# A change to a kernel

A Trainium2 kernel in raw Bass. Each change is traced through the code before it is run; then its result is given, and at the end why.

## The inputs

From the reference program:

~~~python
D_MODEL = 1024
BATCH = 1
SEQ = 128
DEPTH = 4
DEC_BATCH = 1
DEC_SEQ = 128
PAST_LEN = 128
GRID_W = 64
N_MIXERS = 3
N_DN = (DEPTH + 2) // 3
N_SC = (DEPTH + 1) // 3
N_NA = DEPTH // 3
N_DENSE = (DEPTH + 1) // 2
N_MOE = DEPTH // 2
DN_DK = 128
DN_DV = 128
DN_HEADS = D_MODEL // DN_DK
DN_CONV = 3
DN_CHUNK = 64
SC_CONV = 3
NA_HD = 64
NA_HEADS = D_MODEL // NA_HD
WIN_H = 8
WIN_W = 16
NA_QB = WIN_W
NA_KB = 2 * WIN_W
D_FF = 2816
N_EXPERTS = 8
TOP_K = 2
D_FF_EXPERT = 1408
EPS = 1e-6
NEG_INF = -1e30
kernel_name = "hybrid_diffusion_trunk_step"
~~~

The reference program's inputs, by name, type and shape:

~~~text
x_prompt: float32 [1, 128, 1024]
x_sample: float32 [1, 128, 1024]
state_dn: float32 [1, 2, 2, 8, 128, 128]
cache_na_k: float32 [1, 1, 16, 128, 64]
cache_na_v: float32 [1, 1, 16, 128, 64]
c: float32 [1, 1024]
c_ctx: float32 [1024]
ada_w: float32 [4, 1024, 6144]
ada_b: float32 [4, 6144]
norm_mix: float32 [4, 1024]
norm_ffn: float32 [4, 1024]
dn_w_in: float32 [2, 1024, 4096]
dn_w_ab: float32 [2, 1024, 32]
dn_conv: float32 [2, 3, 3072]
dn_a_log: float32 [2, 2, 8]
dn_dt_bias: float32 [2, 2, 8]
dn_norm: float32 [2, 128]
dn_w_out: float32 [2, 1024, 1024]
sc_w_in: float32 [1, 1024, 3072]
sc_conv: float32 [1, 3, 1024]
sc_w_out: float32 [1, 1024, 1024]
na_w_qkv: float32 [1, 1024, 3072]
na_q_norm: float32 [1, 64]
na_k_norm: float32 [1, 64]
na_rpb: float32 [1, 16, 15, 31]
na_w_out: float32 [1, 1024, 1024]
ff_w_gu: float32 [2, 1024, 5632]
ff_w_down: float32 [2, 2816, 1024]
moe_router: float32 [2, 1024, 8]
moe_w_gu: float32 [2, 8, 1024, 2816]
moe_w_down: float32 [2, 8, 1408, 1024]
~~~

## The kernel

This version passes the check below. Parts that the changes do not touch are left out, as marked.

~~~python
from contextlib import ExitStack
import numpy as np
import concourse.bass as bass
from concourse import mybir
ALU = mybir.AluOpType
ACT = mybir.ActivationFunctionType
AX = mybir.AxisListType
F32 = mybir.dt.float32
P = 128
DM = 1024
KC = DM // P
T = 128
NT = 2 * T
# ... lines 14 to 17 left out
DFF, DFE, NE, TOP_K = 2816, 1408, 8, 2
# ... lines 19 to 22 left out
SLOTS = 11
SLOT = 3072
# ... lines 25 to 27 left out
C_ID, C_ONE, C_TF, C_TB, C_BLK, C_NAM, C_LEV = 0, 128, 256, 384, 512, 640, 768
C_RK = C_LEV + LEV * 2 * P
NCONST = C_RK + NE * NE
def shape_constants():
# ... lines 32 to 47 left out
    c[:, C_RK:] = (np.arange(NE)[:, None] > np.arange(NE)[None, :]).reshape(-1)
    return c
# ... lines 50 to 56 stand in the diff
            for _ in range(n):
                while ptr in held:
                    ptr = (ptr + 1) % SLOTS
                landed[ptr] += 16 * dmas
                self.slot.append(ptr)
                self.before.append(holder[ptr])
                self.arrived.append(landed[ptr])
                holder[ptr] = ("unit", len(self.slot) - 1)
                ptr = (ptr + 1) % SLOTS
        for l in range(DEPTH):
            f = {}
            if KIND[l] != "sc":
# ... lines 69 to 75 stand in the diff
            if KIND[l] != "sc":
                for s in held:
                    holder[s] = ("scratch", k)
# ... lines 79 to 85 stand in the diff
def trunk(nc, a, outs):
    y_p, y_s, new_dn, new_k, new_v = outs
    with ExitStack() as ctx:
        def sb(name, shape):
            return ctx.enter_context(nc.sbuf_tensor(name, shape, F32))
        def sem(name):
            return ctx.enter_context(nc.semaphore(name))
        ring = sb("ring", [P, SLOTS, SLOT])
        xT = sb("xT", [P, KC, NT])
        hT = sb("hT", [P, KC, NT])
        cst = sb("cst", [P, NCONST])
        par = sb("par", [P, 9, P])
        mod = sb("mod", [P, 6 * KC, 2])
# ... lines 99 to 102 left out
        work = sb("work", [P, 10240])
        wab = sb("wab", [P, KC, 32])
        rout = sb("rout", [P, KC, NE])
        arow = sb("arow", [P, 32])
        sm = sb("sm", [P, 24, 32])
        ps = ctx.enter_context(nc.psum_tensor("ps", [P, 8, 512], F32))
        rpad = nc.dram_tensor("rpb_rows", (NH * 3, GRID_W * 127), F32, kind="Internal").ap()
        ident = cst[:, C_ID:C_ID + P]
        ones = cst[:, C_ONE:C_ONE + P]
        tri = [cst[:, C_TF:C_TF + P], cst[:, C_TB:C_TB + P]]
# ... lines 113 to 118 left out
        def wk(off, *dims):
            n = int(np.prod(dims))
            assert off + n <= 10240
            v = work[:, off:off + n]
            if len(dims) == 1:
                return v
            names = "abcd"[:len(dims)]
            return v.rearrange("p (%s) -> p %s" % (" ".join(names), " ".join(names)),
                               **dict(zip(names, dims)))
        def scratch(l, off, *dims):
# ... lines 129 to 136 left out
        mixT = wk(0, KC, NT)
        W1, W2, W3, W4 = 2048, 4096, 6144, 8192
        xtok = wk(0, 2, DM)
# ... lines 140 to 148 stand in the diff
        qT, kT, zT = wk(W1, KC, NT), wk(W2, KC, NT), wk(W3, KC, NT)
        vtok = wk(W4, H, 2, P)
        ktok = hT[:, 0:4, :].rearrange("p a b -> p (a b)").rearrange("p (h n) -> p h n", h=H)
# ... lines 152 to 154 left out
        slot_in = [sem(f"slot_in{i}") for i in range(SLOTS)]
        consts_in, x_in, par_in = sem("consts_in"), sem("x_in"), sem("par_in")
        small_in = sem("small_in")
        s0_in, ctx_in, rpb_in, rpb_rows, bias_in = (sem("s0_in"), sem("ctx_in"), sem("rpb_in"),
                                                    sem("rpb_rows"), sem("bias_in"))
        state_out = [sem("state_out0"), sem("state_out1")]
        kv_out, y_out = sem("kv_out"), sem("y_out")
# ... lines 162 to 183 stand in the diff
        SL0 = {0: 0, 3: 12}
        L20 = {0: 0, 2: 12, 3: 20}
# ... lines 186 to 192 stand in the diff
            return 3 if j >= 3 else {0: 2, 1: 2, 2: 5}[j]
        def nth(hd, k):
# ... lines 195 to 197 left out
        def sv(i, *dims):
            n = int(np.prod(dims))
            v = sm[:, i, 0:n]
            if len(dims) == 1:
                return v
            names = "abcd"[:len(dims)]
            return v.rearrange("p (%s) -> p %s" % (" ".join(names), " ".join(names)),
                               **dict(zip(names, dims)))
        DTB, EXPA, U_, BCP, MAX0, AU, EX, LN1, EB, G_, B1, BETA, GC, TG, EG, KD, NEG_EG, BKD = range(18)
        LG, CMB, MX4, GQ = 18, 19, 20, 21
# ... lines 208 to 225 left out
        def pair(t, w):
            return t[:, 2 * w:2 * w + 2, :].rearrange("p c n -> p (c n)")
        block = ctx.enter_context(nc.Block())
        @block.sync
        def _(sp):
# ... lines 231 to 241 stand in the diff
                    sp.wait_ge(kv_out, 32)
                else:
                    sp.wait_ge(d_mix, 4 if m == 0 else 12)
                    for out in state_out:
                        sp.wait_ge(out, 64 if m == 0 else 128)
            def panel(n, w, n0, width):
                slot_free(n)
# ... lines 249 to 260 stand in the diff
                    panel(f["ada"] + i, a["ada_w"][l], 384 * i, 384)
                w_in, w_out = {"dn": (a["dn_w_in"][l // 3], a["dn_w_out"][l // 3]),
# ... lines 263 to 268 left out
                    panel(f["out"] + i, w_out, 256 * i, 256)
                n0 = f["ffn"]
# ... lines 271 to 295 stand in the diff
            sp.wait_ge(y_out, 32)
        @block.gpsimd
        def _(po):
            def rows(k, r0, src):
                po.dma_start(prow[r0:r0 + src.shape[0], k, 0:src.shape[1]], src).then_inc(par_in, 16)
# ... lines 301 to 310 left out
            for half in range(2):
                for r, nm in enumerate(("na_q_norm", "na_k_norm")):
                    po.dma_start(prow[r:r + 1, 6, half * HD:(half + 1) * HD], a[nm]).then_inc(par_in, 16)
            rows(8, 0, a["c_ctx"].rearrange("(n p) -> n p", p=P))
            rows(8, 8, a["c"][0].rearrange("(n p) -> n p", p=P))
            def dn_small(j):
                po.dma_start(wab[:], a["dn_w_ab"][j].rearrange("(k p) n -> p k n", p=P)).then_inc(small_in, 16)
                po.dma_start(arow[0:1, 0:16], a["dn_a_log"][j:j + 1].rearrange("o d h -> o (d h)")) \
                    .then_inc(small_in, 16)
                po.dma_start(arow[0:1, 16:32], a["dn_dt_bias"][j:j + 1].rearrange("o d h -> o (d h)")) \
# ... lines 321 to 327 stand in the diff
                        .then_inc(s0_in, 16)
                for h in range(H):
                    po.wait_ge(a_o, H * i + h + 1)
# ... lines 331 to 333 left out
            po.memset(rpb_sb[0:48, :], 0.0).then_inc(o_z, 1)
            po.wait_ge(o_z, 1)
# ... lines 336 to 338 left out
            po.wait_ge(rpb_in, 16 * NH)
            po.dma_start(rpad.rearrange("r (c u) -> r c u", u=127),
                         rpb_sb[0:48, None, :].to_broadcast([48, GRID_W, 127])).then_inc(rpb_rows, 16)
            dn_states(0)
            po.dma_start(rout[:], a["moe_router"][0].rearrange("(k p) n -> p k n", p=P)).then_inc(small_in, 16)
            po.wait_ge(d_mix, 8)
            po.wait_ge(rpb_rows, 16)
            for r in range(2):
                for r2 in range(2):
                    src = bass.AP(rpad.tensor, (r2 - r + 1) * GRID_W * 127 + 63,
# ... lines 349 to 355 stand in the diff
            po.wait_ge(d_vt, VT0[2] + 2)
            po.dma_start(new_v[0, 0].rearrange("h t d -> t h d"),
                         na_vtok[:, 0, :].rearrange("p (h d) -> p h d", h=NH)).then_inc(kv_out, 16)
            po.wait_ge(d_kt, KT0[2] + 2)
            po.dma_start(new_k[0, 0].rearrange("h t d -> t h d"),
                         ktok_na.rearrange("p (h d) -> p h d", h=NH)).then_inc(kv_out, 16)
            po.wait_ge(kv_out, 32)
            dn_small(1)
            dn_states(3)
            po.dma_start(rout[:], a["moe_router"][1].rearrange("(k p) n -> p k n", p=P)).then_inc(small_in, 16)
            for out in state_out:
                po.wait_ge(out, 8 * H * len(DN_LAYERS))
        @block.tensor
        def _(pe):
            def mm(out, lhsT, rhs, start=True, stop=True, **kw):
                return pe.matmul(out, lhsT, rhs, start=start, stop=stop, **kw)
            def arrive(n):
                pe.wait_ge(slot_in[PLAN.slot[n]], PLAN.arrived[n])
# ... lines 374 to 498 left out
                    def f(h, p, hd, X, Y, Z):
                        if lev == 0:
                            pe.wait_ge(d_qd, hd + 1)
                            pe.wait_ge(a_qe, hd + 1)
                        else:
                            pe.wait_ge(d_u, nth(hd, lev - 1))
                        for c, d, g in combos():
                            ins = pe.transpose(cols(X, c), UU(l, p)[:, c, :], ident)
                        ins.then_inc(p_t, 1)
                    return f
                def s_m(lev):
                    def f(h, p, hd, X, Y, Z):
                        pe.wait_ge(a_t, nth(hd, lev - 1))
                        for c, d, g in combos():
                            ins = mm(cols(X, c), AT(l, p)[:, c, :], TT(l, p)[:, c, :])
                        ins.then_inc(p_m, 1)
                    return f
                def s_mu(lev):
                    def f(h, p, hd, X, Y, Z):
                        pe.wait_ge(d_m, nth(hd, lev - 1))
                        for c, d, g in combos():
                            ins = mm(cols(Y, c), MM(l, p)[:, c, :], UU(l, p)[:, c, :])
                        ins.then_inc(p_mu, 1)
# ... lines 522 to 574 left out
            def attention(l):
# ... lines 576 to 639 left out
                for j in range(KC):
                    if j + 1 < KC:
# ... lines 642 to 669 stand in the diff
                    if not first or j >= 3:
                        pe.wait_ge(d_act, it * SLOTS + (c0 + j - last_in(j) + 1))
                    w = ring[:, PLAN.slot[n], 0:2 * KC * P].rearrange("p (v k n) -> p v k n", v=2, k=KC)
                    for v in range(2):
                        for k in range(KC):
                            if first and j == 0 and v == 0:
                                pe.wait_ge(d_h, 8 * (2 * l + 1) + k + 1)
                                pe.wait_ge(a_h, 8 * (2 * l + 1) + k + 1)
                            ins = mm(ps[:, FB[j % 3], v * NT:(v + 1) * NT], w[:, v, k, :], hT[:, k, :],
                                     k == 0, k == KC - 1)
# ... lines 680 to 687 stand in the diff
                                 act_s[:, j % 3, :], start and k % 2 == 0, stop, skip_group_check=True)
                    return ins.then_inc(unit_done, 1)
                gate_up(0, 0, True)
# ... lines 691 to 700 left out
            for l in range(DEPTH):
                ada(l)
                norm(2 * l)
# ... lines 704 to 710 stand in the diff
                    g, ch = m // 2, 4 * (m % 2) + c
                    ins = pe.transpose(ps[:, [0, 1, 6, 7][m], c * P:(c + 1) * P], xT[:, ch, g * P:(g + 1) * P], ident)
                ins.then_inc(p_fin, 1)
        @block.scalar
        def _(act):
            chained = [0]
            def link(ins):
                chained[0] += 1
                ins.then_inc(a_chain, 1)
                act.wait_ge(a_chain, chained[0])
            def f(out, in_, fn, **kw):
                return act.activation(out, in_, fn, **kw)
# ... lines 723 to 726 left out
            f(csil[:].rearrange("p g k -> p (g k)"), par[:, 8, 0:16], ACT.Silu).then_inc(a_pro, 1)
            def norm(s):
                for half in range(2):
                    if s > 0:
                        act.wait_ge(d_x, 4 * s - 2 + 2 * half)
                    else:
                        act.wait_ge(d_pro, 6)
                    f(hT[:, 4 * half:4 * half + 4, :], xT[:, 4 * half:4 * half + 4, :], ACT.Square).then_inc(a_sq, 1)
                act.wait_ge(p_ss, s + 1)
                link(f(rstd[:], ps[:, 7, 0:NT], ACT.Ln, scale=1.0 / DM, bias=eps[:, 0:1]))
                f(rstd[:], rstd[:], ACT.Exp, scale=-0.5).then_inc(a_rs, 1)
# ... lines 738 to 824 left out
            def attention(l):
                u = PLAN.first[l]["in"]
                dest = [pair(t, w) for t in (qT, kT, mixT) for w in range(4)]
                for w in range(12):
                    act.wait_ge(unit_done, u + w + 1)
                    f(dest[w], ps[:, w % 2, :], ACT.Copy).then_inc(a_pj, 1)
# ... lines 831 to 849 left out
                def after(j):
                    p = j % 2
                    act.wait_ge(p_pt, j + 1)
                    f(PT(p)[:, 0, :], ps[:, 4, 0:384], ACT.Copy).then_inc(a_pt, 1)
                    act.wait_ge(p_av, j + 1)
                    f(mixT[:, j, :], ps[:, 6 + p, 0:NT], ACT.Copy).then_inc(a_mix, 1)
                soft(0)
                for j in range(KC):
                    expo(j)
# ... lines 859 to 874 stand in the diff
                        act.wait_ge(d_act, it * SLOTS + (c0 + j - last_in(j) + 1))
# ... lines 876 to 889 stand in the diff
            def link(ins):
                chained[0] += 1
                ins.then_inc(d_chain, 1)
                dve.wait_ge(d_chain, chained[0])
            tt, ts, stt, cp = dve.tensor_tensor, dve.tensor_scalar, dve.scalar_tensor_tensor, dve.tensor_copy
            dve.memset(eps[:], EPS)
            for b in range(4):
                dve.wait_ge(p_pro, b + 1)
                cp(pair(xT, b), ps[:, 2 + b, :]).then_inc(d_pro, 1)
# ... lines 899 to 904 left out
            ts(sv(GQ, 2)[:, 0:1], ones[:, 0:1], float(HD) ** -0.5, None, ALU.mult).then_inc(d_pro, 2)
            def modulation(l):
                dve.wait_ge(d_x, 8 * l)
                for i in range(17):
                    if i < 16:
                        dve.wait_ge(unit_done, PLAN.first[l]["ada"] + i + 1)
                        if i >= 2:
                            dve.wait_ge(p_at, 16 * l + i - 1)
                        cp(ada_rows[:, i % 2, :], ps[:, i % 2, 0:384]).then_inc(d_ae, 1)
# ... lines 914 to 936 left out
            def residual(b, bank, col):
# ... lines 938 to 942 left out
                ins.then_inc(d_x, 1)
            def out_proj(l):
                for i in range(4):
                    dve.wait_ge(unit_done, PLAN.first[l]["out"] + i + 1)
# ... lines 947 to 953 left out
            def conv2(ys, xs, ws):
                def v(t):
                    return t.rearrange("p (g n) -> p g n", g=2)
                for tap, first in ((1, True), (0, False), (2, False)):
# ... lines 958 to 963 left out
                    if tap != 2:
                        link(ins)
                return ins
            def bc(x, d, n):
# ... lines 968 to 974 stand in the diff
                    ins = dve.memset(CB(l, b)[:, :, :, 129:130], 0.0)
                ins.then_inc(d_conv, 1)
# ... lines 977 to 990 left out
                ts(sv(MAX0, 32), sv(U_, 32), 0.0, None, ALU.max).then_inc(d_gate, 1)
                dve.wait_ge(rpb_rows, 16)
                for m in range(4):
                    dve.wait_ge(p_vt, VT0[l] + m + 1)
                    cp(vtok[:, 2 * m:2 * m + 2].rearrange("p h g n -> p (h g n)"), ps[:, 4 + m % 2, :]).then_inc(d_vt, 1)
                for w in range(8):
                    t = pair(qT if w < 4 else kT, w % 4)
                    dve.wait_ge(a_l2r, L20[l] + w + 1)
                    stt(t, t, float(P) ** -0.5 if w < 4 else 1.0, RS(l, w % 2), ALU.mult, ALU.mult).then_inc(d_l2, 1)
# ... lines 1000 to 1015 left out
                def col(k, d, g, h):
                    n = (2 * d + g) * H + h
                    return sv(k, 32)[:, n:n + 1]
# ... lines 1019 to 1050 left out
                    def f(h, p, hd, X, Y, Z):
                        dve.wait_ge(p_m, nth(hd, lev - 1))
                        halves(ps4(X), level(lev), MM(l, p), ALU.mult).then_inc(d_m, 1)
                    return f
                def s_u(lev):
                    def f(h, p, hd, X, Y, Z):
                        dve.wait_ge(p_mu, nth(hd, lev - 1))
                        tt(UU(l, p), UU(l, p), ps4(Y), ALU.subtract).then_inc(d_u, 1)
# ... lines 1059 to 1112 left out
            def attention(l):
# ... lines 1114 to 1122 left out
                for w in range(8):
                    t = pair(qT if w < 4 else kT, w % 4)
                    dve.wait_ge(a_l2r, L20[l] + w + 1)
                    stt(t, t, sv(GQ, 2)[:, 1:2] if w < 4 else par[:, 6, 1:2], RS(l, w % 2),
                        ALU.mult, ALU.mult).then_inc(d_l2, 1)
                for m in range(2):
                    dve.wait_ge(p_kt, KT0[l] + m + 1)
                    cp(ktok_na[:, 512 * m:512 * m + 512], ps[:, 4 + m, :]).then_inc(d_kt, 1)
                def local(j):
# ... lines 1132 to 1138 left out
                    mx = sv(MX4, 32)[:, 8 * p:8 * p + 4]
                    dve.tensor_reduce(mx[:, 0:2], SS(p)[:, :, 0:2 * P], AX.X, ALU.max)
                    link(dve.tensor_reduce(mx[:, 2:4], SS(p)[:, :, 2 * P:3 * P], AX.X, ALU.max))
                    ts(mx, mx, -1.0, None, ALU.mult).then_inc(d_max, 1)
# ... lines 1143 to 1153 left out
                for j in range(KC):
                    if j + 1 < KC:
                        local(j + 1)
# ... lines 1157 to 1167 stand in the diff
                tt(rk[:, 0], other, own, ALU.is_gt)
                link(tt(rk[:, 1], other, own, ALU.is_equal))
                lower = cst[:, C_RK:C_RK + 64].rearrange("p (e f) -> p e f", e=NE)
                for g in range(2):
# ... lines 1172 to 1204 stand in the diff
                    for j in range(SLOTS):
                        unit(it, j, False)
                dve.wait_ge(unit_done, PLAN.first[l]["ffn"] + SLOTS * revs)
                for b in range(4):
                    residual(b, 2 + b, 40)
            for l in range(DEPTH):
                modulation(l)
                norm(2 * l)
# ... lines 1213 to 1219 stand in the diff
_INS = ["x_prompt", "x_sample", "state_dn", "cache_na_k", "cache_na_v", "c", "c_ctx", "ada_w", "ada_b",
# ... lines 1221 to 1237 left out
~~~

## The check

Each version is built for the chip and then run in the instruction-level simulator with its race detector on. The run must end, and the outputs must be finite and agree with the reference within bounds. A version can fail by a data race, a semaphore race, a deadlock, NaN or inf, wrong values, a read of memory that it has not written, or a refusal by the build. The simulator fills memory that was never written with NaN and refuses most reads of bytes that still belong to an earlier tile.

## Change 1, to the kernel above

~~~diff
--- before.py
+++ after.py
@@ -50,7 +50,7 @@
 class Plan:
     def __init__(self):
         self.first, self.slot, self.before, self.arrived = [], [], [], []
-        self.scratch, self.scratch_before = {}, {}
+        self.scratch, self.scratch_before, self.moe_slot, self.moe_before = {}, {}, {}, {}
         holder, landed, ptr, held, k = [None] * SLOTS, [0] * SLOTS, 0, [], 0
         def add(n, dmas):
             nonlocal ptr
@@ -69,7 +69,9 @@
                 s0 = ptr if ptr + SCR <= SLOTS else 0
                 held = list(range(s0, s0 + SCR))
                 self.scratch[l] = s0
-                self.scratch_before[l] = max([holder[s][1] for s in held if holder[s]], default=None)
+                kinds = [holder[x] for x in held if holder[x]]
+                self.scratch_before[l] = ("moe" if any(k == "moe" for k, _ in kinds) else
+                                          max([m for _, m in kinds], default=None))
             for name, n, d in (("ada", 16, 1), ("in", {"dn": 16, "sc": 12, "na": 12}[KIND[l]], 1), ("out", 4, 1)):
                 f[name] = len(self.slot)
                 add(n, d)
@@ -79,7 +81,13 @@
                 k += 1
             held = []
             f["ffn"] = len(self.slot)
-            add(SLOTS * (2 if l % 2 == 0 else NE), 3)
+            if l % 2 == 0:
+                add(SLOTS * (DFF // DFE), 3)
+            else:
+                self.moe_slot[l] = [(ptr + j) % SLOTS for j in range(SLOTS)]
+                self.moe_before[l] = [holder[x] for x in self.moe_slot[l]]
+                for j, x in enumerate(self.moe_slot[l]):
+                    holder[x] = ("moe", j)
             self.first.append(f)
 PLAN = Plan()
 DN_LAYERS = [l for l in range(DEPTH) if KIND[l] == "dn"]
@@ -140,9 +148,18 @@
         prow = wk(2048, 9, P)
         gate_s = wk(W1, 3, NT)
         act_s = wk(W1 + 768, 3, NT)
-        rk = wk(W1 + 1536, 2, 2, NE * NE).rearrange("p a b (e f) -> p a b e f", e=NE)
-        comb_b = wk(W2, NE, NT)
         ada_rows = wk(W2, 2, 384)
+        h_tok = wk(0, 2, DM)
+        xg = wk(2048, KC, P)
+        y_sum = wk(3072, KC, NT)
+        y_e = wk(5120, DM)
+        G_sel, G_cmb = wk(6144, 2, P), wk(6400, 2, P)
+        S_cmb = wk(6656, NT)
+        mg_s, ma_s, ma_T = wk(6912, 2, P), wk(7168, 2, P), wk(7424, 2, P)
+        iota = wk(7680, P)
+        slotv, combv = wk(7808, 2, 2 * NE + 1), wk(7842, 2, 2 * NE + 1)
+        rk = wk(7876, 2, 2, NE * NE).rearrange("p a b (e f) -> p a b e f", e=NE)
+        rounds = wk(8132, 1).bitcast(mybir.dt.int32)
         sc_b, sc_c = wk(W1, 2, 2, NT), wk(W1 + 1024, 2, 2, NT)
         sc_cu = wk(W2, 2, 2, 2, 130)
         sc_y = wk(W3, 2, 2, NT)
@@ -162,22 +179,27 @@
         unit_done = sem("unit_done")
         p_pro, p_ss, p_gu, p_ab, p_at = (sem("p_" + n) for n in ("pro", "ss", "gu", "ab", "at"))
         d_ae, d_ar = sem("d_ae"), sem("d_ar")
-        p_l2, p_vt, p_kt, p_ct, p_rt, p_cb, p_fin = (sem("p_" + n) for n in ("l2", "vt", "kt", "ct", "rt", "cb", "fin"))
+        p_l2, p_vt, p_kt, p_ct, p_fin = (sem("p_" + n) for n in ("l2", "vt", "kt", "ct", "fin"))
         p_kk, p_m, p_mu, p_t, p_ks, p_y, p_z, p_tz, p_o = (
             sem("p_" + n) for n in ("kk", "m", "mu", "t", "ks", "y", "z", "tz", "o"))
         p_s, p_pt, p_av = sem("p_s"), sem("p_pt"), sem("p_av")
         d_chain, d_pro, d_mod, d_x, d_h, d_prod, d_act, d_mix, d_conv, d_l2, d_vt, d_kt, d_ct = (
             sem("d_" + n) for n in ("chain", "pro", "mod", "x", "h", "prod", "act", "mix", "conv", "l2",
                                     "vt", "kt", "ct"))
-        d_gate, d_lg, d_comb, d_fin = sem("d_gate"), sem("d_lg"), sem("d_comb"), sem("d_fin")
+        d_gate, d_fin = sem("d_gate"), sem("d_fin")
         d_dec, d_qd, d_m, d_u, d_r0, d_y, d_z, d_v = (
             sem("d_" + n) for n in ("dec", "qd", "m", "u", "r0", "y", "z", "v"))
         d_loc, d_max, d_p, d_pt = (sem("d_" + n) for n in ("loc", "max", "p", "pt"))
         a_chain, a_pro, a_sq, a_rs, a_h, a_pj, a_sl, a_silu, a_l2sq, a_l2r, a_gate = (
             sem("a_" + n) for n in ("chain", "pro", "sq", "rs", "h", "pj", "sl", "silu", "l2sq", "l2r", "gate"))
-        a_dec, a_qe, a_t, a_o, a_lg, a_cb = (sem("a_" + n) for n in ("dec", "qe", "t", "o", "lg", "cb"))
+        a_dec, a_qe, a_t, a_o = (sem("a_" + n) for n in ("dec", "qe", "t", "o"))
         a_cp, a_exp, a_pt, a_mix = (sem("a_" + n) for n in ("cp", "exp", "pt", "mix"))
         o_z = sem("o_z")
+        moe_in = [sem(f"moe_in{x}") for x in range(SLOTS)]
+        S = {n: sem(f"m_{n}") for n in
+             ("p_gu", "p_tr", "p_down", "p_sc", "p_st", "p_ga", "p_ht", "p_rt",
+              "a_silu", "a_at", "a_y", "a_s", "a_xg", "a_ht", "a_lg",
+              "d_act", "d_y", "d_sc", "d_gc", "d_g", "d_xg", "d_ht", "d_sel", "d_np", "d_lg")}
         ctx.enter_context(nc.allow_non_contiguous_dma("weight panels and small parameters"))
         IN_UNITS = {"dn": 16, "sc": 12, "na": 12}
         PJ0 = {0: 0, 1: 16, 2: 24, 3: 36}
@@ -186,7 +208,7 @@
         VT0, KT0 = {0: 0, 2: 4, 3: 8}, {0: 0, 2: 2, 3: 4}
         MIX0 = {0: 0, 1: 4, 3: 8}
         SMALL = {0: 48, 1: 64, 3: 112}
-        FFN0 = [0, 22, 110, 132]
+        FFN0 = {0: 0, 2: 22}
         FB = [0, 1, 7]
         ROWS = [64, 64, 64, 64, 73, 24, 2, 73, 16]
         def last_in(j):
@@ -231,11 +253,15 @@
             sp.dma_start(cst[:], a["consts"]).then_inc(consts_in, 16)
             sp.dma_start(xtok[:, 0, :], a["x_prompt"][0]).then_inc(x_in, 16)
             sp.dma_start(xtok[:, 1, :], a["x_sample"][0]).then_inc(x_in, 16)
+            done = [0]
             def slot_free(n):
                 if PLAN.before[n] is None:
                     return
-                kind, m = PLAN.before[n]
-                if kind == "unit":
+                free(*PLAN.before[n])
+            def free(kind, m):
+                if kind == "moe":
+                    sp.wait_ge(S["p_down"], done[0] * SLOTS + (m - SLOTS + 1))
+                elif kind == "unit":
                     sp.wait_ge(unit_done, m + 1)
                 elif m == 1:
                     sp.wait_ge(a_mix, KC)
@@ -249,12 +275,12 @@
                 dst = ring[:, PLAN.slot[n], 0:KC * width].rearrange("p (k n) -> p k n", k=KC)
                 sp.dma_start(dst, w[:, n0:n0 + width].rearrange("(k p) n -> p k n", p=P)) \
                     .then_inc(slot_in[PLAN.slot[n]], 16)
-            def ffn_unit(s, gate, up, down):
+            def ffn_unit(s, landed, gate, up, down):
                 g = ring[:, s, 0:KC * P].rearrange("p (k n) -> p k n", k=KC)
                 v = ring[:, s, KC * P:2 * KC * P].rearrange("p (k n) -> p k n", k=KC)
-                sp.dma_start(g, gate).then_inc(slot_in[s], 16)
-                sp.dma_start(v, up).then_inc(slot_in[s], 16)
-                sp.dma_start(ring[:, s, 2 * KC * P:SLOT], down).then_inc(slot_in[s], 16)
+                sp.dma_start(g, gate).then_inc(landed, 16)
+                sp.dma_start(v, up).then_inc(landed, 16)
+                sp.dma_start(ring[:, s, 2 * KC * P:SLOT], down).then_inc(landed, 16)
             for l in range(DEPTH):
                 f = PLAN.first[l]
                 for i in range(16):
@@ -271,25 +297,37 @@
                 def dense(it, j):
                     gu, dn = a["ff_w_gu"][l // 2], a["ff_w_down"][l // 2]
                     c = it * DFE + j * P
-                    ffn_unit(PLAN.slot[n0 + j],
+                    ffn_unit(PLAN.slot[n0 + j], slot_in[PLAN.slot[n0 + j]],
                              gu[:, bass.ds(c, P)].rearrange("(k p) n -> p k n", p=P),
                              gu[:, bass.ds(c + DFF, P)].rearrange("(k p) n -> p k n", p=P),
                              dn[bass.ds(c, P), :])
                 def expert(it, j):
                     gu, dn = a["moe_w_gu"][l // 2], a["moe_w_down"][l // 2]
-                    e = bass.ds(it, 1)
-                    ffn_unit(PLAN.slot[n0 + j],
+                    e, x = bass.ds(it, 1), PLAN.moe_slot[l][j]
+                    ffn_unit(x, moe_in[x],
                              gu[e, :, j * P:(j + 1) * P].rearrange("e (k p) n -> p (e k) n", p=P),
                              gu[e, :, DFE + j * P:DFE + (j + 1) * P].rearrange("e (k p) n -> p (e k) n", p=P),
                              dn[e, j * P:(j + 1) * P, :].rearrange("e p n -> (e p) n"))
-                unit = dense if l % 2 == 0 else expert
-                for j in range(SLOTS):
-                    slot_free(n0 + j)
-                    unit(0, j)
-                with sp.Fori(1, 2 if l % 2 == 0 else NE) as it:
+                if l % 2 == 0:
                     for j in range(SLOTS):
-                        sp.wait_ge(unit_done, it * SLOTS + (n0 + j - SLOTS + 1))
-                        unit(it, j)
+                        slot_free(n0 + j)
+                        dense(0, j)
+                    with sp.Fori(1, DFF // DFE) as it:
+                        for j in range(SLOTS):
+                            sp.wait_ge(unit_done, it * SLOTS + (n0 + j - SLOTS + 1))
+                            dense(it, j)
+                else:
+                    for j in range(SLOTS):
+                        if PLAN.moe_before[l][j]:
+                            free(*PLAN.moe_before[l][j])
+                        expert(0, j)
+                    sp.wait_ge(S["d_np"], l // 2 + 1)
+                    n_more = sp.value_load(rounds[0:1, 0:1], min_val=NE - 1, max_val=2 * NE - 1)
+                    with sp.Fori(0, n_more) as r:
+                        for j in range(SLOTS):
+                            sp.wait_ge(S["p_down"], (done[0] + r) * SLOTS + (j + 1))
+                            expert((r + 1) % NE, j)
+                    done[0] = sp.snap(done[0] + n_more + 1)
             sp.wait_ge(d_fin, 4)
             sp.dma_start(y_p[0], xtok[:, 0, :]).then_inc(y_out, 16)
             sp.dma_start(y_s[0], xtok[:, 1, :]).then_inc(y_out, 16)
@@ -321,7 +359,7 @@
                     .then_inc(small_in, 16)
             def dn_states(l):
                 i, j = DN_LAYERS.index(l), l // 3
-                if PLAN.scratch_before[l] is not None:
+                if isinstance(PLAN.scratch_before[l], int):
                     po.wait_ge(unit_done, PLAN.scratch_before[l] + 1)
                 for d in range(2):
                     po.dma_start(S0(l)[:, d], a["state_dn"][0, j, d].rearrange("h k v -> k h v")) \
@@ -349,7 +387,8 @@
                                   [[126, GRID_W], [3 * GRID_W * 127, NH], [1, GRID_W]])
                     po.dma_start(na_bias[r * GRID_W:(r + 1) * GRID_W, :, r2 * GRID_W:(r2 + 1) * GRID_W],
                                  src).then_inc(bias_in, 16)
-            po.wait_ge(unit_done, PLAN.scratch_before[2] + 1)
+            assert PLAN.scratch_before[2] == "moe"
+            po.wait_ge(d_x, 16)
             po.dma_start(kctok.rearrange("p (h d) -> p h d", h=NH),
                          a["cache_na_k"][0, 0].rearrange("h l d -> l h d")).then_inc(ctx_in, 16)
             po.dma_start(vctx, a["cache_na_v"][0, 0].rearrange("h l d -> l h d")).then_inc(ctx_in, 16)
@@ -642,28 +681,125 @@
                         scores(j + 1)
                     values(j)
                 pe.wait_ge(a_mix, KC)
-            def router(l):
-                i, s = l // 2, 2 * l + 1
+            done = [0]
+            def experts(l):
+                s, i, q0 = 2 * l + 1, l // 2, done[0]
                 pe.wait_ge(d_h, 8 * s + 8)
                 pe.wait_ge(a_h, 8 * s + 8)
                 pe.wait_ge(small_in, SMALL[l] + (16 if l == 3 else 0))
                 for g in range(2):
                     for k in range(KC):
-                        ins = mm(ps[:, 6, 8 * g:8 * g + 8], hT[:, k, g * P:(g + 1) * P], rout[:, k, :],
+                        ins = mm(ps[:, 2, 8 * g:8 * g + 8], hT[:, k, g * P:(g + 1) * P], rout[:, k, :],
                                  k == 0, k == KC - 1)
-                ins.then_inc(p_rt, 1)
-                pe.wait_ge(d_comb, i + 1)
-                for e in range(NE):
-                    for g in range(2):
-                        ins = mm(ps[:, 2 + e // 2, (e % 2) * NT + g * P:(e % 2) * NT + (g + 1) * P],
-                                 sv(CMB, 2, NE)[:, g, e:e + 1].to_broadcast([P, P]), ident)
-                    if e % 2 == 1:
-                        ins.then_inc(p_cb, 1)
+                ins.then_inc(S["p_rt"], 1)
+                for m in range(4):
+                    for c in range(4):
+                        g, k = m // 2, 4 * (m % 2) + c
+                        ins = pe.transpose(ps[:, 4 + m, c * P:(c + 1) * P], hT[:, k, g * P:(g + 1) * P], ident)
+                    ins.then_inc(S["p_ht"], 1)
+                pe.wait_ge(S["d_sel"], i + 1)
+                sel = sv(22, 2, NE)
+                mm(ps[:, 3, 0:8], tri[0], sel[:, 0, :])
+                mm(ps[:, 3, 8:16], tri[0], sel[:, 1, :], True, False)
+                mm(ps[:, 3, 8:16], ones, sel[:, 0, :], False, True)
+                mm(ps[:, 3, 16:24], ones, sel[:, 0, :], True, False)
+                mm(ps[:, 3, 16:24], ones, sel[:, 1, :], False, True)
+                mm(ps[:, 3, P:2 * P], ones, tri[0]).then_inc(S["p_rt"], 1)
+                pe.wait_ge(S["d_np"], i + 1)
+                n_more = pe.value_load(rounds[0:1, 0:1], min_val=NE - 1, max_val=2 * NE - 1)
+                def gather(half):
+                    for c in range(4):
+                        k = 4 * half + c
+                        for g in range(2):
+                            ins = mm(ps[:, 4 + half, c * P:(c + 1) * P], h_tok[:, g, k * P:(k + 1) * P],
+                                     G_sel[:, g, :], g == 0, g == 1)
+                    ins.then_inc(S["p_ga"], 1)
+                pe.wait_ge(S["a_ht"], 2 * i + 2)
+                pe.wait_ge(S["d_ht"], 2 * i + 2)
+                pe.wait_ge(S["d_g"], q0 + (i + 1))
+                gather(0)
+                gather(1)
+                def gate_up(q, j, first):
+                    x = PLAN.moe_slot[l][j]
+                    pe.wait_ge(moe_in[x], q * 48 + 48)
+                    if j == 0:
+                        pe.wait_ge(S["a_xg"], q + (i + 1))
+                        pe.wait_ge(S["d_xg"], q + (i + 1))
+                    if not first or j >= 2:
+                        pe.wait_ge(S["d_act"], q * SLOTS + (j - 1 if j >= 2 else -j))
+                    w = ring[:, x, 0:2 * KC * P].rearrange("p (v k n) -> p v k n", v=2, k=KC)
+                    for k in range(KC):
+                        ins = mm(ps[:, j % 2, 0:2 * P], xg[:, k, :], w[:, :, k, :], k == 0, k == KC - 1)
+                    ins.then_inc(S["p_gu"], 1)
+                def turn(q, j, first):
+                    pe.wait_ge(S["d_act"], q * SLOTS + (j + 1))
+                    if not first or j >= 2:
+                        pe.wait_ge(S["a_at"], q * SLOTS + (j - 1 if j >= 2 else -j))
+                    pe.transpose(ps[:, 6 + j % 2, 0:P], ma_s[:, j % 2, :], ident).then_inc(S["p_tr"], 1)
+                def down(q, j, first):
+                    pe.wait_ge(S["a_at"], q * SLOTS + (j + 1))
+                    if j == 0 and not first:
+                        pe.wait_ge(S["a_y"], q)
+                        pe.wait_ge(S["d_y"], q)
+                    w = ring[:, PLAN.moe_slot[l][j], 2 * KC * P:SLOT]
+                    for x in range(2):
+                        ins = mm(ps[:, 2 + x, :], ma_T[:, j % 2, :], w[:, 512 * x:512 * x + 512],
+                                 j == 0, j == SLOTS - 1)
+                    ins.then_inc(S["p_down"], 1)
+                def scatter(q, m):
+                    if m == 0:
+                        pe.wait_ge(S["a_y"], q + 1)
+                        pe.wait_ge(S["d_y"], q + 1)
+                        pe.wait_ge(S["a_s"], q + 1)
+                    if m >= 2:
+                        pe.wait_ge(S["d_sc"], q * 4 + (m - 1))
+                    for c in range(2):
+                        k = 2 * m + c
+                        ins = mm(ps[:, 4 + m % 2, c * NT:(c + 1) * NT], y_e[:, k * P:(k + 1) * P], S_cmb)
+                    ins.then_inc(S["p_sc"], 1)
+                def body(q, first):
+                    for j in range(SLOTS):
+                        gate_up(q, j, first)
+                        if j >= 1:
+                            turn(q, j - 1, first)
+                        elif not first:
+                            turn(q - 1, SLOTS - 1, False)
+                        if j >= 2:
+                            down(q, j - 2, first)
+                        elif not first:
+                            down(q - 1, SLOTS - 2 + j, False)
+                        if 3 <= j < 7 and not first:
+                            scatter(q - 1, j - 3)
+                        if j == 7:
+                            pe.wait_ge(S["d_gc"], q + 1)
+                            if not first:
+                                pe.wait_ge(S["d_sc"], q * 4 - 1)
+                            for g in range(2):
+                                ins = pe.transpose(ps[:, 4, g * P:(g + 1) * P], G_cmb[:, g, :], ident)
+                            ins.then_inc(S["p_st"], 1)
+                        if j == 8:
+                            pe.wait_ge(S["a_s"], q + 1)
+                            pe.wait_ge(S["d_g"], q + (i + 2))
+                            gather(0)
+                        if j == 9:
+                            if not first:
+                                pe.wait_ge(S["d_sc"], q * 4)
+                            gather(1)
+                body(q0, True)
+                with pe.Fori(0, n_more) as r:
+                    body(q0 + 1 + r, False)
+                last = pe.snap(q0 + n_more)
+                end = done[0] = pe.snap(last + 1)
+                turn(last, SLOTS - 1, False)
+                down(last, SLOTS - 2, False)
+                down(last, SLOTS - 1, False)
+                pe.wait_ge(S["a_xg"], end + (i + 1))
+                pe.wait_ge(S["d_xg"], end + (i + 1))
+                for m in range(4):
+                    scatter(last, m)
             def ffn(l):
                 n0, c0 = PLAN.first[l]["ffn"], FFN0[l]
-                revs = 2 if l % 2 == 0 else NE
-                if l % 2 == 1:
-                    router(l)
+                revs = DFF // DFE
                 def gate_up(it, j, first):
                     n = n0 + j
                     pe.wait_ge(slot_in[PLAN.slot[n]], it * 48 + PLAN.arrived[n])
@@ -680,8 +816,6 @@
                     ins.then_inc(p_gu, 1)
                 def down(it, j, start=False, stop=False):
                     pe.wait_ge(d_act, it * SLOTS + (c0 + j + 1))
-                    if start and l % 2 == 1:
-                        pe.wait_ge(a_cb, 4 * (l // 2 + 1))
                     w = ring[:, PLAN.slot[n0 + j], 2 * KC * P:SLOT]
                     for k in range(KC):
                         ins = mm(ps[:, 2 + k // 2, (k % 2) * NT:(k % 2 + 1) * NT], w[:, k * P:(k + 1) * P],
@@ -704,7 +838,7 @@
                 {"dn": deltanet, "sc": shortconv, "na": attention}[KIND[l]](l)
                 out_proj(l)
                 norm(2 * l + 1)
-                ffn(l)
+                (experts if l % 2 else ffn)(l)
             pe.wait_ge(d_x, 8 * DEPTH)
             for m in range(4):
                 for c in range(4):
@@ -859,16 +993,55 @@
                     if j + 1 < KC:
                         soft(j + 1)
                     after(j)
+            done = [0]
+            def experts(l):
+                i, q0 = l // 2, done[0]
+                act.wait_ge(S["d_lg"], i + 1)
+                f(sv(CMB, 16), sv(CMB, 16), ACT.Exp).then_inc(S["a_lg"], 1)
+                for m in range(0, 4, 2):
+                    act.wait_ge(S["p_ht"], 4 * i + m + 1)
+                    f(h_tok[:, m // 2, 0:512], ps[:, 4 + m, :], ACT.Copy).then_inc(S["a_ht"], 1)
+                def tokens(q, first):
+                    act.wait_ge(S["p_ga"], q * 2 + (2 * i + 1))
+                    if not first:
+                        act.wait_ge(S["p_gu"], q * SLOTS)
+                    f(xg[:, 0:4, :].rearrange("p k n -> p (k n)"), ps[:, 4, :], ACT.Copy).then_inc(S["a_xg"], 1)
+                def turned(q, j, first):
+                    act.wait_ge(S["p_tr"], q * SLOTS + (j + 1))
+                    if not first or j >= 2:
+                        act.wait_ge(S["p_down"], q * SLOTS + (j - 1 if j >= 2 else -j))
+                    f(ma_T[:, j % 2, :], ps[:, 6 + j % 2, 0:P], ACT.Copy).then_inc(S["a_at"], 1)
+                def output(q):
+                    act.wait_ge(S["p_down"], q * SLOTS + SLOTS)
+                    f(y_e[:, 0:512], ps[:, 2, :], ACT.Copy).then_inc(S["a_y"], 1)
+                def body(q, first):
+                    for j in range(SLOTS):
+                        act.wait_ge(S["p_gu"], q * SLOTS + (j + 1))
+                        if not first or j >= 2:
+                            act.wait_ge(S["d_act"], q * SLOTS + (j - 1 if j >= 2 else -j))
+                        f(mg_s[:, j % 2, :], ps[:, j % 2, 0:P], ACT.Silu).then_inc(S["a_silu"], 1)
+                        if j >= 1:
+                            turned(q, j - 1, first)
+                        elif not first:
+                            turned(q - 1, SLOTS - 1, False)
+                        if j == 1 and not first:
+                            output(q - 1)
+                        if j == 7:
+                            act.wait_ge(S["p_st"], q + 1)
+                            f(S_cmb, ps[:, 4, 0:NT], ACT.Copy).then_inc(S["a_s"], 1)
+                    tokens(q + 1, False)
+                tokens(q0, True)
+                act.wait_ge(S["d_np"], i + 1)
+                n_more = act.value_load(rounds[0:1, 0:1], min_val=NE - 1, max_val=2 * NE - 1)
+                body(q0, True)
+                with act.Fori(0, n_more) as r:
+                    body(q0 + 1 + r, False)
+                last = act.snap(q0 + n_more)
+                end = done[0] = act.snap(last + 1)
+                turned(last, SLOTS - 1, False)
+                output(last)
             def ffn(l):
-                c0, revs = FFN0[l], 2 if l % 2 == 0 else NE
-                if l % 2 == 1:
-                    i = l // 2
-                    act.wait_ge(d_lg, i + 1)
-                    f(sv(CMB, 16), sv(CMB, 16), ACT.Exp).then_inc(a_lg, 1)
-                    for b in range(4):
-                        act.wait_ge(p_cb, 4 * i + b + 1)
-                        f(comb_b[:, 2 * b:2 * b + 2, :].rearrange("p e n -> p (e n)"), ps[:, 2 + b, :],
-                          ACT.Copy).then_inc(a_cb, 1)
+                c0 = FFN0[l]
                 def unit(it, j, first):
                     act.wait_ge(p_gu, it * SLOTS + (c0 + j + 1))
                     if not first or j >= 3:
@@ -876,14 +1049,14 @@
                     f(gate_s[:, j % 3, :], ps[:, FB[j % 3], 0:NT], ACT.Silu).then_inc(a_silu, 1)
                 for j in range(SLOTS):
                     unit(0, j, True)
-                with act.Fori(1, revs) as it:
+                with act.Fori(1, DFF // DFE) as it:
                     for j in range(SLOTS):
                         unit(it, j, False)
             for l in range(DEPTH):
                 norm(2 * l)
                 {"dn": deltanet, "sc": shortconv, "na": attention}[KIND[l]](l)
                 norm(2 * l + 1)
-                ffn(l)
+                (experts if l % 2 else ffn)(l)
         @block.vector
         def _(dve):
             chained = [0]
@@ -968,7 +1141,7 @@
                 return x
             def deltanet(l):
                 i = DN_LAYERS.index(l)
-                if PLAN.scratch_before[l] is not None:
+                if isinstance(PLAN.scratch_before[l], int):
                     dve.wait_ge(unit_done, PLAN.scratch_before[l] + 1)
                 for b in range(2):
                     dve.memset(CB(l, b)[:, :, :, 0:1], 0.0)
@@ -1157,11 +1330,12 @@
                     weigh(j)
                     dve.wait_ge(p_pt, j + 1)
                     cp(PT(j % 2)[:, 1, :], ps[:, 5, 0:384]).then_inc(d_pt, 1)
+            done = [0]
             def routing(l):
                 i = l // 2
-                dve.wait_ge(p_rt, i + 1)
+                dve.wait_ge(S["p_rt"], 2 * i + 1)
                 lg, e = sv(LG, 2, NE), sv(CMB, 2, NE)
-                link(cp(sv(LG, 16), ps[:, 6, 0:16]))
+                link(cp(sv(LG, 16), ps[:, 2, 0:16]))
                 shape = [P, 2, NE, NE]
                 other = lg[:, :, None, :].to_broadcast(shape)
                 own = lg[:, :, :, None].to_broadcast(shape)
@@ -1172,33 +1346,109 @@
                     ins = tt(rk[:, 1, g], rk[:, 1, g], lower, ALU.mult)
                 link(ins)
                 link(tt(rk[:, 0], rk[:, 0], rk[:, 1], ALU.add))
-                rank, mx = sv(22, 16), sv(23, 4)
-                dve.tensor_reduce(rank, rk[:, 0].rearrange("p g e f -> p (g e) f"), AX.X, ALU.add)
+                sel, mx = sv(22, 16), sv(23, 4)
+                dve.tensor_reduce(sel, rk[:, 0].rearrange("p g e f -> p (g e) f"), AX.X, ALU.add)
                 link(dve.tensor_reduce(mx[:, 0:2], lg, AX.X, ALU.max))
-                link(ts(rank, rank, float(TOP_K), None, ALU.is_lt))
-                tt(e, lg, mx[:, 0:2, None].to_broadcast([P, 2, NE]), ALU.subtract).then_inc(d_lg, 1)
-                dve.wait_ge(a_lg, i + 1)
-                link(tt(sv(CMB, 16), sv(CMB, 16), rank, ALU.mult))
+                ts(sel, sel, float(TOP_K), None, ALU.is_lt).then_inc(S["d_sel"], 1)
+                dve.wait_ge(S["d_sel"], i + 1)
+                tt(e, lg, mx[:, 0:2, None].to_broadcast([P, 2, NE]), ALU.subtract).then_inc(S["d_lg"], 1)
+                dve.wait_ge(S["a_lg"], i + 1)
+                link(tt(sv(CMB, 16), sv(CMB, 16), sel, ALU.mult))
                 link(dve.tensor_reduce(mx[:, 2:4], e, AX.X, ALU.add))
                 link(dve.reciprocal(mx[:, 2:4], mx[:, 2:4]))
-                tt(e, e, mx[:, 2:4, None].to_broadcast([P, 2, NE]), ALU.mult).then_inc(d_comb, 1)
-                dve.wait_ge(a_cb, 4 * (i + 1))
+                link(dve.memset(combv, 0.0))
+                link(dve.memset(slotv, -1.0))
+                for half in range(2):
+                    c = slice(NE * half, NE * half + NE)
+                    tt(combv[:, :, c], e, mx[:, 2:4, None].to_broadcast([P, 2, NE]), ALU.mult)
+                dve.wait_ge(S["p_rt"], 2 * i + 2)
+                link(tt(slotv[:, :, 0:NE], ps[:, 3, 0:16].rearrange("p (g e) -> p g e", g=2),
+                        sv(22, 2, NE), ALU.mult))
+                link(ts(slotv[:, :, 0:NE], slotv[:, :, 0:NE], -1.0, None, ALU.add))
+                ts(slotv[:, :, NE:2 * NE], slotv[:, :, 0:NE], -float(P), None, ALU.add)
+                ts(iota, ps[:, 3, P:2 * P], -1.0, None, ALU.add)
+                link(dve.tensor_reduce(mx[:, 0:1], ps[:, 3, 16:24], AX.X, ALU.max))
+                link(ts(mx[:, 1:2], mx[:, 0:1], float(P), float(NE), ALU.is_gt, ALU.mult))
+                ts(rounds, mx[:, 1:2], float(NE - 1), None, ALU.add).then_inc(S["d_np"], 1)
+                dve.wait_ge(S["d_np"], i + 1)
+                for m in range(1, 4, 2):
+                    dve.wait_ge(S["p_ht"], 4 * i + m + 1)
+                    cp(h_tok[:, m // 2, 512:1024], ps[:, 4 + m, :]).then_inc(S["d_ht"], 1)
+            def experts(l):
+                i, q0 = l // 2, done[0]
+                routing(l)
+                def col(t, g, q):
+                    return t[:, g, q:q + 1] if isinstance(q, int) else t[:, g, bass.ds(q, 1)]
+                def chosen(q, r, first):
+                    if not first:
+                        dve.wait_ge(S["p_ga"], q * 2 + 2 * i)
+                    for g in range(2):
+                        ins = ts(G_sel[:, g, :], iota, col(slotv, g, r), None, ALU.is_equal)
+                    ins.then_inc(S["d_g"], 1)
+                def weighted(q, r, first):
+                    if not first:
+                        dve.wait_ge(S["p_st"], q)
+                    for g in range(2):
+                        ins = ts(G_cmb[:, g, :], iota, col(slotv, g, r), col(combv, g, r),
+                                 ALU.is_equal, ALU.mult)
+                    ins.then_inc(S["d_gc"], 1)
+                def tokens(q, first):
+                    dve.wait_ge(S["p_ga"], q * 2 + (2 * i + 2))
+                    if not first:
+                        dve.wait_ge(S["p_gu"], q * SLOTS)
+                    cp(xg[:, 4:8, :].rearrange("p k n -> p (k n)"), ps[:, 5, :]).then_inc(S["d_xg"], 1)
+                def output(q):
+                    dve.wait_ge(S["p_down"], q * SLOTS + SLOTS)
+                    cp(y_e[:, 512:1024], ps[:, 3, :]).then_inc(S["d_y"], 1)
+                def add_up(q, m):
+                    dve.wait_ge(S["p_sc"], q * 4 + (m + 1))
+                    t = pair(y_sum, m)
+                    tt(t, t, ps[:, 4 + m % 2, :], ALU.add).then_inc(S["d_sc"], 1)
+                def body(r, first):
+                    q = q0 + r
+                    for j in range(SLOTS):
+                        dve.wait_ge(S["a_silu"], q * SLOTS + (j + 1))
+                        if not first or j >= 2:
+                            dve.wait_ge(S["p_tr"], q * SLOTS + (j - 1 if j >= 2 else -j))
+                        tt(ma_s[:, j % 2, :], mg_s[:, j % 2, :], ps[:, j % 2, P:2 * P], ALU.mult) \
+                            .then_inc(S["d_act"], 1)
+                        if j == 1 and not first:
+                            output(q - 1)
+                        if 3 <= j < 7 and not first:
+                            add_up(q - 1, j - 3)
+                        if j == 5:
+                            weighted(q, r, first)
+                        if j == 6:
+                            chosen(q + 1, r + 1, False)
+                    tokens(q + 1, False)
+                chosen(q0, 0, True)
+                link(dve.memset(y_sum, 0.0))
+                tokens(q0, True)
+                n_more = dve.value_load(rounds[0:1, 0:1], min_val=NE - 1, max_val=2 * NE - 1)
+                body(0, True)
+                with dve.Fori(0, n_more) as r:
+                    body(r + 1, False)
+                last = dve.snap(q0 + n_more)
+                end = done[0] = dve.snap(last + 1)
+                output(last)
+                for m in range(4):
+                    add_up(last, m)
+                dve.wait_ge(S["d_sc"], end * 4)
+                for b in range(4):
+                    for k in (2 * b, 2 * b + 1):
+                        for g in range(2):
+                            t = slice(g * P, (g + 1) * P)
+                            ins = stt(xT[:, k, t], y_sum[:, k, t], mod[:, 40 + k, g:g + 1], xT[:, k, t],
+                                      ALU.mult, ALU.add)
+                    ins.then_inc(d_x, 1)
             def ffn(l):
-                c0, revs, moe = FFN0[l], 2 if l % 2 == 0 else NE, l % 2 == 1
-                if moe:
-                    routing(l)
-                    m0 = 4 + (0 if l == 1 else SLOTS * NE)
+                c0, revs = FFN0[l], DFF // DFE
                 def unit(it, j, first):
                     dve.wait_ge(a_silu, it * SLOTS + (c0 + j + 1))
                     if not first or j >= 3:
                         dve.wait_ge(unit_done, it * SLOTS + (PLAN.first[l]["ffn"] + j - last_in(j) + 1))
-                    ins = tt(act_s[:, j % 3, :], gate_s[:, j % 3, :], ps[:, FB[j % 3], NT:2 * NT], ALU.mult)
-                    if moe:
-                        ins.then_inc(d_prod, 1)
-                        dve.wait_ge(d_prod, it * SLOTS + (m0 + j + 1))
-                        cb = comb_b[:, bass.ds(it, 1), :].rearrange("p e n -> p (e n)")
-                        ins = tt(act_s[:, j % 3, :], act_s[:, j % 3, :], cb, ALU.mult)
-                    ins.then_inc(d_act, 1)
+                    tt(act_s[:, j % 3, :], gate_s[:, j % 3, :], ps[:, FB[j % 3], NT:2 * NT], ALU.mult) \
+                        .then_inc(d_act, 1)
                 for j in range(SLOTS):
                     unit(0, j, True)
                 with dve.Fori(1, revs) as it:
@@ -1213,7 +1463,7 @@
                 {"dn": deltanet, "sc": shortconv, "na": attention}[KIND[l]](l)
                 out_proj(l)
                 norm(2 * l + 1)
-                ffn(l)
+                (experts if l % 2 else ffn)(l)
             for m in range(4):
                 dve.wait_ge(p_fin, m + 1)
                 cp(xtok[:, m // 2, 512 * (m % 2):512 * (m % 2) + 512], ps[:, [0, 1, 6, 7][m], :]).then_inc(d_fin, 1)
~~~

### Trace

1. Hunks in order.
- Plan: MoE layers leave the unit numbering; `moe_slot`, `moe_before` and holder kind "moe" are new.
- Work map: `rk`, `comb_b` removed; `h_tok` through `rounds` placed in `work` 0..8133.
- Semaphores: `moe_in` (11) and dict `S`; p_rt, p_cb, d_lg, d_comb, a_lg, a_cb dropped. FFN0 is {0:0, 2:22}.
- SP: `free`, `ffn_unit` with a landed semaphore, expert loop with run-time count.
- Pool: `scratch_before` int test; the wait before `kctok` becomes d_x 16.
- PE: `experts` with gather, gate_up, turn, down, scatter on banks 0 to 7.
- ACT: `experts`, copies and Silu.
- DVE: routing to slots, `experts`, final residual from `y_sum`.

2. Plan. Do dense counts survive? Dense layers add 11*2 = 22 units; experts no longer increment `unit_done` or d_act, so FFN0[2] = 22 agrees. After layer 1 all 11 slots hold "moe", so scratch_before[2] is "moe" and the assert holds. After layer 2 the 22 units cover every slot, so scratch_before[3] is an int and the isinstance guards work. Layer 0 has no kinds and gives None.

3. Ring hand-over. A unit on a moe slot waits p_down >= done*11 + (m - 10). With 8 rounds and m = 0 that is 78, which is down(7,0): count 7*11+1 = 78. The expert loop with r = 0, j = 0 waits p_down 1, round 0's own use. `moe_in[x]` gains 48 per round over all 11 slots in both layers, matching `q * 48 + 48`.

4. Rounds. `rounds` is 7, or 15 when some expert has more than 128 tokens. `chosen` reaches column r+1 = 16 at most; `slotv` is 17 wide and column 16 keeps -1, so the last gather selects nothing. All loaders of `rounds` wait d_np first. The layer 3 rewrite follows the layer 1 reads through p_down.

5. Odd SLOTS parity. Buffer j%2 at j = 0 was last used by j = 10 of the previous round, since 10%2 = 0. `-j` gives q*11 for j = 0 and q*11-1 for j = 1, that is (q-1,10) and (q-1,9). Correct for d_act, a_at, p_tr and p_down.

6. Deadlock at a round boundary, q = 1. PE: gate_up(1,0), turn(0,10), down(0,9), gate_up(1,1), turn(1,0), down(0,10). ACT: silu(1,0), turned(0,10), silu(1,1), turned(1,0) needing p_down 11, then output(0). turn(1,0) needs a_at 11, already given by turned(0,10). No cycle. At j = 7 ACT waits p_st, PE waits d_gc from DVE's j = 5, and nothing PE needs first comes from ACT later. It advances.

7. Gather counts. The initial pair gives p_ga 2q0+2i+2; body q's gather(0) makes 2q+2i+3, which is tokens(q+1)'s `(q+1)*2 + (2i+1)`. d_g: initial q0+i+1, j = 6 gives q+i+2. These agree.

8. PSUM banks. Bank 4: scatter m = 0 and 2, then the S transposes after d_sc 4q-1, then gather(0) after a_s. Bank 5: gather(1) after d_sc 4q. Banks 2 and 3: down(q,0) waits a_y and d_y. Banks 0 and 1: Silu, then the DVE read behind a_silu, then gate_up behind d_act. No two engines meet there.

9. y_e: may output(q) overwrite it under scatter(q-1)? It waits p_down for (q,10), which PE issues after scatter(q-1,3); the TensorE page of the Trainium skill says matmuls complete in program order. Closed. S_cmb closes likewise, as p_st follows scatter 3.

10. Routing arithmetic. Inclusive prefix through `tri[0]`, times sel, minus 1 gives -1 for unselected tokens; the overflow half subtracts 128. The contents of `tri[0]` are left out. Operand placement is legal: one PSUM input per DVE instruction.

11. Work map against other users. Floats: h_tok 0..2048, xg ..3072, y_sum ..5120, y_e ..6144, G_sel ..6400, G_cmb ..6656, S_cmb ..6912, mg_s, ma_s, ma_T ..7680, iota ..7808, slotv, combv ..7876, rk ..8132, rounds. The old MoE scratch ended at comb_b: 4096+2048 = 6144. So 6144..8133 is newly occupied during layer 1's MoE. Who else writes there meanwhile?

12. Pool does `po.wait_ge(d_mix, 8)`, rpb_rows, then four DMAs into `na_bias`. d_mix 8 is the end of layer 1's mixer (MIX0[1] = 4, plus 4), before layer 1's experts; nothing makes these DMAs wait for d_x 16, which stands only before `kctok`. So `na_bias` may fill while the experts run. Its definition is left out.

13. What the printed lines say of its place. The DMAs precede the scratch wait, so it is not ring scratch. It holds 16 heads by 128, 2048 floats or 8 KiB. Bytes per partition: ring 135168, work 40960, xT and hT 16384, par 4608, sm 3072, wab 1024, constants about 9 KiB; near 211 thousand of the SBUF page's 208 KiB (212992). A separate 8 KiB buffer hardly fits, so `work` is left. Attention holds mixT, qT and kT in 0..6144, leaving W3 (6144..8192) or W4 (8192..10240).

14. W3 or W4? The d_mix 8 wait waits out shortconv, whose printed buffers end with `sc_y = wk(W3, 2, 2, NT)` at 6144..7168 and never touch W4. For W4, d_mix 4 would have been enough. The wait therefore points to W3. There G_sel, S_cmb, ma_T, slotv and `rounds` are written and read by DVE, ACT and PE with no order against the bias DMAs. If it lies at W4, the map stays clear by 59 floats.

15. Remaining: the final residual waits d_sc end*4 and gives four d_x, as before. `ada_rows` (4096..4864) is rewritten only after modulation's d_x wait. `rout` and small_in counts are unchanged.

16. Weighing. Counts, banks and round order close. The open place is the new use of 6144..8133 while Pool's `na_bias` DMAs, released by d_mix 8, may be in flight; the printed wait makes an overlap likelier than not, though the defining line is unseen. Expected first failure: a data race between those DMAs and the MoE buffers of layer 1. Should the bias sit at W4, a pass is expected.

Verdict before the run: it fails with a data race (chance of passing: 42 in 100).

### Result

The version failed with a data race.

~~~text
RaceCondition: Single-core race (core 0)
WRITE(work) without proper synchronization with prior op WRITE(work) that updates bias_in to 16, but this WRITE only waited on bias_in >= 0. The prior op is SDMA packets on SWDGE queue 0 (qPoolDynamic) engines 0,1,2,3,4,5,6,7,8,9,10,11,12,13,14,15 (#60 on engine 0).
Prior Instruction I-1157 :  PL DMACopy wait:S[rpb_rows]>=16 out=[dt.float32@work_set+6144:[[10240, 64], [128, 16], [1, 64]]] in=[dt.float32@rpb_rows_set+8191:[[126, 64], [24384, 16], [1, 64]]] queue=qPoolDynamic mode=Copy oob_is_err=True cce_op=AluOpType.bypass single_packet=False ant_dge_precooked=False  update:S[bias_in]+=16
Current Instruction I-11063 : DVE TensorTensor wait:S[d_chain]>=112 out=[dt.float32@work_set+7876:[[10240, 128], [1, 128]]] in=[dt.float32@sm_set+576:[[768, 128], [8, 2], [0, 8], [1, 8]], dt.float32@sm_set+576:[[768, 128], [1, 16], [0, 8]]] op=AluOpType.is_gt 
~~~

## Trying a fix

Steps 11 to 14 found this fault. I-1157 is a Pool bias DMA at `work` 6144, which settles W3; I-11063 is the DVE `is_gt` into `rk` at 7876, unordered through `bias_in`. The DMAs have to wait until layer 1's experts finish, `d_x` 16.

~~~diff
--- before.py
+++ after.py
@@ -380,5 +380,5 @@
             dn_states(0)
             po.dma_start(rout[:], a["moe_router"][0].rearrange("(k p) n -> p k n", p=P)).then_inc(small_in, 16)
-            po.wait_ge(d_mix, 8)
+            po.wait_ge(d_x, 16)
             po.wait_ge(rpb_rows, 16)
             for r in range(2):
~~~

The sixteenth `d_x` comes from layer 1's last residual, after `d_sc` reports the last scatter; the gathers, transposes and SP's load of `rounds` precede it through `p_ga`, `p_tr` and `moe_in`. Nothing before layer 2's attention should need the bias, and Pool already waited for this count before `kctok`, so no cycle appears. The count is unchanged. The risk is a second fault in the new expert loops that the early race hid. Chance of passing: 82 in 100.

The patched version passed the check.

The run confirms that releasing the bias DMAs at `d_x` 16 closes the race in the simulator; the patched version was not run on a chip. The patch cures the fault and gives up any overlap of those DMAs with layer 1's experts. The later wait before `kctok` is now redundant. That nothing before layer 2's attention reads the bias rests on lines left out here; the pass bears it out in the simulator. Moving `G_sel` through `rounds` up by 2048 floats would end at 10181 of 10240 and likely keep the overlap, untested.

## Why change 1 failed

The rule is the message's: two writes of the same bytes, one by a DMA and one by an engine, need proper synchronization, here an ordering wait. Before the change the MoE scratch ended with `comb_b`, at 4096 + 2048 = 6144, just below the bias, so `po.wait_ge(d_mix, 8)` was enough. A chip would be exposed too: the page "Trainium Architecture — The Big Picture" of the Trainium skill calls unsynced concurrent access a real hazard, and the bias values or the routing scratch could be overwritten.

The trace in hindsight. The forecast was right. Steps 11 to 14 decided it: the new use of 6144 to 8133, bias DMAs released by d_mix 8, and W3 inferred although the definition of `na_bias` is left out. The message settles that doubt, and it names a write to `rk`, which step 14's list of buffers omits. Step 13's space sum and step 14's reading of the wait were inference; the message confirms where they led, but not the sum itself. Step 2 rested in part on the omitted layer kinds, step 15 in part on left-out lines for `rout` and small_in, and step 10 left `tri[0]` open. The patched version's pass bears on the other steps in the simulator only.

To carry over. When a change lays new buffers over a shared scratch tensor, list every other access to those bytes, early prefetch DMAs included, and check that waits order each one against the new uses. A prefetch whose data must survive the new uses has to be released after the new last use, not the old one.
